# A change to a kernel

A Trainium2 kernel in Tile for eight cores. Each change is traced through the code before it is run; then its result is given, and at the end why.

## The reference

~~~python
import jax, jax.numpy as jnp
from jax import lax
import numpy as np
D_MODEL = 2048
BATCH = 1
SEQ = 512
DEPTH = 1
D_A = D_MODEL // 2
HEAD_SIZE = 64
N_HEADS_A = D_A // HEAD_SIZE
LORA_W = 64
LORA_A = 64
D_B = D_MODEL // 2
CONV_GROUPS = 16
CONV_WIDTH = 3
N_BRANCH = 2
RMS_EPS = 1e-6
GN_EPS = 64e-5
COLS_A = 3 * D_A + LORA_W + LORA_A
OFF_ZA = COLS_A
OFF_B = OFF_ZA + D_A
OFF_GATE = OFF_B + 4 * D_B
N_IN = OFF_GATE + N_BRANCH * D_MODEL
kernel_name = "hybrid_rwkv7_shortconv_gated_merge"
def rms_norm(x, g):
    xf = x.astype(jnp.float32)
    y = xf * lax.rsqrt(jnp.mean(xf * xf, axis=-1, keepdims=True) + RMS_EPS)
    return (y * g.astype(jnp.float32)).astype(x.dtype)
def shift_time(u, n):
    return jnp.pad(u, ((0, 0), (n, 0), (0, 0)))[:, : u.shape[1]]
def wkv7_scan(r, decay, k, v, kk, b):
    def step(S, inp):
        r_t, w_t, k_t, v_t, kk_t, b_t = inp
        sa = jnp.einsum('bhvk,bhk->bhv', S, -kk_t)
        S = (S * w_t[:, :, None, :]
             + sa[..., None] * b_t[:, :, None, :]
             + v_t[..., None] * k_t[:, :, None, :])
        y_t = jnp.einsum('bhvk,bhk->bhv', S, r_t)
        return S, y_t
    xs = (jnp.swapaxes(r, 0, 1), jnp.swapaxes(decay, 0, 1), jnp.swapaxes(k, 0, 1),
          jnp.swapaxes(v, 0, 1), jnp.swapaxes(kk, 0, 1), jnp.swapaxes(b, 0, 1))
    bsz, _, nh, n = r.shape
    S0 = jnp.zeros((bsz, nh, n, n), jnp.float32)
    _, y = lax.scan(step, S0, xs)
    return jnp.swapaxes(y, 0, 1)
def rwkv7_mix(pa, w0, w2, a0, a2, k_k, k_a, r_k, lnx_g, lnx_b):
    bsz, t, _ = pa.shape
    pa = pa.astype(jnp.float32)
    r = pa[..., :D_A]
    k = pa[..., D_A:2 * D_A]
    v = pa[..., 2 * D_A:3 * D_A]
    xw = pa[..., 3 * D_A:3 * D_A + LORA_W]
    xa = pa[..., 3 * D_A + LORA_W:]
    f = lambda p: p.astype(jnp.float32)
    w_log = -jax.nn.softplus(-(f(w0) + jnp.tanh(xw) @ f(w2))) - 0.5
    decay = jnp.exp(-jnp.exp(w_log))
    a = jax.nn.sigmoid(f(a0) + xa @ f(a2))
    hs = (bsz, t, N_HEADS_A, HEAD_SIZE)
    kk = (k * f(k_k)).reshape(hs)
    kk = kk / jnp.maximum(jnp.sqrt(jnp.sum(kk * kk, axis=-1, keepdims=True)), 1e-12)
    k = k * (1.0 + (a - 1.0) * f(k_a))
    r_h, k_h, v_h = r.reshape(hs), k.reshape(hs), v.reshape(hs)
    b_h = kk * a.reshape(hs)
    y = wkv7_scan(r_h, decay.reshape(hs), k_h, v_h, kk, b_h)
    mu = jnp.mean(y, axis=-1, keepdims=True)
    var = jnp.mean(jnp.square(y - mu), axis=-1, keepdims=True)
    y = ((y - mu) * lax.rsqrt(var + GN_EPS)).reshape(bsz, t, D_A) * f(lnx_g) + f(lnx_b)
    bonus = jnp.sum(r_h * k_h * f(r_k), axis=-1, keepdims=True) * v_h
    return y + bonus.reshape(bsz, t, D_A)
def short_conv_mix(pb, conv_w):
    bg = pb[..., :D_B]
    cg = pb[..., D_B:2 * D_B]
    hb = pb[..., 2 * D_B:]
    u = cg * hb
    y = conv_w[0] * shift_time(u, 2) + conv_w[1] * shift_time(u, 1) + conv_w[2] * u
    return bg * y
def setup_float32(seed: int = 0) -> dict:
    key = jax.random.key(0)
    ks = jax.random.split(key, 24)
    L, D = DEPTH, D_MODEL
    nrm = lambda k, s, sc: jax.random.normal(k, s, jnp.float32) * sc
    return {
        "x": nrm(ks[0], (BATCH, SEQ, D), 1.0),
        "c": nrm(ks[1], (BATCH, D), 1.0),
        "ada_w": nrm(ks[2], (L, D, 3 * D), 0.5 * D ** -0.5),
        "ada_b": nrm(ks[3], (L, 3 * D), 0.01),
        "pre_gain": 1.0 + nrm(ks[4], (L, D), 0.05),
        "post_gain": 1.0 + nrm(ks[5], (L, D), 0.05),
        "w_in": nrm(ks[6], (L, D, N_IN), D ** -0.5),
        "mu_shift": jax.random.uniform(ks[7], (L, COLS_A), jnp.float32),
        "w0": nrm(ks[8], (L, D_A), 1.0),
        "w2": nrm(ks[9], (L, LORA_W, D_A), 0.5 * LORA_W ** -0.5),
        "a0": nrm(ks[10], (L, D_A), 0.5),
        "a2": nrm(ks[11], (L, LORA_A, D_A), 0.5 * LORA_A ** -0.5),
        "k_k": 0.85 + nrm(ks[12], (L, D_A), 0.05),
        "k_a": 1.0 + nrm(ks[13], (L, D_A), 0.05),
        "r_k": nrm(ks[14], (L, N_HEADS_A, HEAD_SIZE), 0.1),
        "lnx_gain": 1.0 + nrm(ks[15], (L, D_A), 0.05),
        "lnx_bias": nrm(ks[16], (L, D_A), 0.01),
        "conv_w": nrm(ks[17], (L, CONV_WIDTH, D_B), CONV_WIDTH ** -0.5),
        "p_a": nrm(ks[18], (L, D_A, D), D_A ** -0.5),
        "p_b": nrm(ks[19], (L, D_B, D), D_B ** -0.5),
        "w_out": nrm(ks[20], (L, D, D), D ** -0.5),
    }
def reference_float32(x, c, ada_w, ada_b, pre_gain, post_gain, w_in, mu_shift, w0, w2, a0, a2,
              k_k, k_a, r_k, lnx_gain, lnx_bias, conv_w, p_a, p_b, w_out):
    D = D_MODEL
    c_act = jax.nn.silu(c)
    for l in range(DEPTH):
        mod = c_act @ ada_w[l] + ada_b[l]
        shift = mod[:, None, :D]
        scale = mod[:, None, D:2 * D]
        gate = mod[:, None, 2 * D:]
        h = rms_norm(x, pre_gain[l]) * (1.0 + scale) + shift
        proj = h @ w_in[l]
        pa = proj[..., :COLS_A]
        pa = pa + (shift_time(pa, 1) - pa) * mu_shift[l]
        z_a = proj[..., OFF_ZA:OFF_B]
        pb = proj[..., OFF_B:OFF_B + 3 * D_B]
        z_b = proj[..., OFF_B + 3 * D_B:OFF_GATE]
        g_a = proj[..., OFF_GATE:OFF_GATE + D]
        g_b = proj[..., OFF_GATE + D:]
        y_a = rwkv7_mix(pa, w0[l], w2[l], a0[l], a2[l], k_k[l], k_a[l], r_k[l],
                        lnx_gain[l], lnx_bias[l]).astype(x.dtype)
        y_a = (y_a * jax.nn.silu(z_a)) @ p_a[l]
        y_b = (short_conv_mix(pb, conv_w[l]) * jax.nn.silu(z_b)) @ p_b[l]
        m = jax.nn.sigmoid(g_a) * y_a + jax.nn.sigmoid(g_b) * y_b
        o = m @ w_out[l]
        x = x + gate * rms_norm(o, post_gain[l])
    return x
_drawn_inputs = setup_float32
def setup_float32(seed=0):
    import zlib
    import numpy as np
    out = dict(_drawn_inputs(seed))
    spreads = {}
    factors = {'ada_b': 4.421,
     'post_gain': 3.69,
     'w2': 3.985,
     'k_k': 36.959,
     'k_a': 4.656,
     'lnx_gain': 6.495,
     'lnx_bias': 51.062}
    for name, (base, spread) in spreads.items():
        noise = np.random.default_rng([zlib.crc32(name.encode()), seed]).standard_normal(out[name].shape)
        drawn = base * np.exp(spread * noise) if base else spread * noise
        out[name] = __import__('jax').numpy.asarray(drawn.astype(out[name].dtype))
    for name, factor in factors.items():
        out[name] = (out[name] * factor).astype(out[name].dtype)
    return out
def setup_inputs():
    return {k: jnp.asarray(v).astype(jnp.bfloat16) for k, v in setup_float32(0).items()}
def reference(**inputs):
    out = reference_float32(**{k: v.astype(jnp.float32) for k, v in inputs.items()})
    return jax.tree.map(lambda v: v.astype(jnp.bfloat16), out)
~~~

## The kernel

This version passes the check below.

~~~python
import concourse.bass as bass
from concourse import mybir
BF = mybir.dt.bfloat16
F32 = mybir.dt.float32
ALU = mybir.AluOpType
ACT = mybir.ActivationFunctionType
AX = mybir.AxisListType
KAP = 0.6065306597126334
ALL = ("core_a", "core_b", "hbm")
G = [list(range(8))]
def input_shard_spec():
    s1 = (None, ALL)
    return {
        "x": (None, None, ALL),
        "pre_gain": s1, "post_gain": s1,
        "w0": s1, "a0": s1, "k_k": s1, "k_a": s1,
        "lnx_gain": s1, "lnx_bias": s1,
        "r_k": (None, ALL, None),
        "w2": (None, None, ALL), "a2": (None, None, ALL),
        "conv_w": (None, None, ALL),
        "p_a": (None, None, ALL), "p_b": (None, None, ALL), "w_out": (None, None, ALL),
    }
def kernel(tc, ins, outs):
    nc = tc.nc
    out = outs[0]
    V, S, P, T = nc.vector, nc.scalar, nc.gpsimd, nc.tensor
    pid = nc.sync.partition_id()
    with tc.sbuf_pool(name="sb", bufs=1) as sb, \
         tc.sbuf_pool(name="rf", bufs=11) as rf, \
         tc.sbuf_pool(name="rb", bufs=7) as rb, \
         tc.sbuf_pool(name="cj", bufs=4) as cj, \
         tc.psum_pool(name="pj", bufs=3) as pj, \
         tc.psum_pool(name="sc", bufs=4) as sc, \
         tc.psum_pool(name="sm", bufs=1) as sm, \
         tc.sbuf_pool(name="mr", bufs=2) as mr:
        def t_(shape, dt, name):
            return sb.tile(shape, dt, name=name)
        def f_(name):
            return rf.tile([128, 512], F32, name=name, tag="rf")
        def b_(name):
            return rb.tile([128, 512], BF, name=name, tag="rb")
        TAGS = {"P1": "ta", "P8": "ta", "N4t": "ta", "X3": "ta", "T1": "tb", "T4": "tb", "X1": "tb",
                "T2": "tc", "TD": "tc", "X2": "tc", "P2": "td", "NN": "td", "P4": "te", "N2": "te"}
        def c_(shape, dt, name):
            return cj.tile(shape, dt, name=name, tag=TAGS.get(name[:-1], name[:-1]))
        def pjt():
            return pj.tile([128, 512], F32, name="pjt")
        def sct(shape):
            return sc.tile(shape, F32, name="sct")
        def smt(shape):
            return sm.tile(shape, F32, name="smt")
        def after(a, b):
            tc.add_manual_dep(a.ins, b.ins.name, mybir.DependencyInfo(mybir.DependencyClass.NoSync, mybir.DependencyReason.SCHED_ONLY), reason="queue order")
            return a
        SY = nc.sync
        wv = ins["w_in"].rearrange("l (ko p) n -> p (l ko) n", p=128)
        av = ins["ada_w"].rearrange("l (ko p) n -> p (l ko) n", p=128)
        mu, ab = ins["mu_shift"], ins["ada_b"]
        crow = t_([16, 128], BF, "crow")
        arow = t_([10, 128], BF, "arow")
        prow = t_([14, 128], BF, "prow")
        xs = t_([128, 4, 256], BF, "xs")
        ada = sb.tile([128, 2, 16, 256], BF, name="ada", tag="big1")
        l2 = t_([128, 128], BF, "l2")
        S.dma_start(out=xs[:], in_=ins["x"].rearrange("b (j p) d -> p (b j) d", p=128))
        SY.dma_start(out=crow[:], in_=ins["c"].rearrange("b (k p) -> (b k) p", p=128))
        def adal(q, k0, k1):
            return SY.dma_start(out=ada[:, q, k0:k1], in_=av[:, k0:k1, bass.ds(pid * 256 + q * 2048, 256)])
        adal(1, 0, 8)
        adal(0, 0, 8)
        for q in range(3):
            SY.dma_start(out=arow[4 + 2 * q:6 + 2 * q, :], in_=ab[:, bass.ds(pid * 256 + q * 2048, 256)].rearrange("l (i p) -> (l i) p", p=128))
        SY.dma_start(out=arow[0:2, :], in_=ins["pre_gain"].rearrange("l (i p) -> (l i) p", p=128))
        SY.dma_start(out=arow[2:4, :], in_=ins["post_gain"].rearrange("l (i p) -> (l i) p", p=128))
        SY.dma_start(out=prow[7:10, :], in_=mu[:, 0:3072].rearrange("l (s c) -> (l s) c", s=3)[:, bass.ds(pid * 128, 128)])
        warm = t_([128, 1], F32, "warm")
        V.memset(warm[:], 0.0)
        S.activation(warm[:], warm[:], ACT.Tanh)
        W = {}
        gate = [None]
        wlk = sb.tile([128, 4, 16, 128], BF, name="wlk", tag="big3")
        def gated(d):
            if gate[0] is not None:
                tc.add_manual_dep(d.ins, gate[0].ins.name, mybir.DependencyInfo(mybir.DependencyClass.Sync, mybir.DependencyReason.DATA), reason="after gather")
        def ld(o, i):
            gated(SY.dma_start(out=o, in_=i))
        def wload(name, off, n, dst=None, dyn=True):
            W[name] = t_([128, 16, n], BF, "w_" + name) if dst is None else dst
            for kh in range(2):
                ks = slice(kh * 8, kh * 8 + 8)
                ld(W[name][:, ks, :], wv[:, ks, bass.ds(pid * n + off, n)] if dyn else wv[:, ks, off:off + n])
        mhalf = t_([128, 8], F32, "mhalf")
        P.memset(mhalf[:], -0.5)
        def rpow(o, i):
            return P.tensor_tensor(out=o, in0=i, in1=mhalf[:, 0:i.shape[-1]], op=ALU.pow)
        ones = t_([128, 128], BF, "ones")
        V.memset(ones[:], 1.0)
        def sel(o, i, pat, op, base, cm):
            P.affine_select(out=o, in_=i, pattern=pat, compare_op=op, fill=0.0, base=base, channel_multiplier=cm)
        ident = t_([128, 128], BF, "ident")
        sel(ident[:], ones[:], [[-1, 128]], ALU.is_equal, 0, 1)
        for i, n in enumerate(["w0", "a0", "k_k", "k_a"]):
            P.dma_start(out=prow[i:i + 1, :], in_=ins[n][:, :])
        P.dma_start(out=prow[4:5, :], in_=ins["r_k"].rearrange("l h n -> l (h n)"))
        one5 = t_([128, 512], BF, "one5")
        V.memset(one5[:], 1.0)
        par = t_([128, 64], F32, "par")
        pr = lambda i: par[:, i:i + 1]
        pp = smt([128, 16])
        T.matmul(pp[:], lhsT=crow[:], rhs=ident[0:16, 0:16], start=True, stop=True)
        cth = t_([128, 16], F32, "cth")
        S.activation(cth[:], pp[:], ACT.Tanh, scale=0.5)
        chalf = t_([128, 16], F32, "chalf")
        V.tensor_scalar(out=chalf[:], in0=pp[:], scalar1=0.5, scalar2=None, op0=ALU.mult)
        cact = t_([128, 16], BF, "cact")
        V.scalar_tensor_tensor(out=cact[:], in0=cth[:], scalar=1.0, in1=chalf[:], op0=ALU.add, op1=ALU.mult)
        mU = t_([128, 2, 256], BF, "mU")
        sel(mU[:, 1, 0:128], ones[:], [[1, 128]], ALU.is_gt, 0, -1)
        sel(mU[:, 1, 128:256], ones[:], [[1, 128]], ALU.is_ge, 0, -1)
        mL = t_([128, 128], BF, "mL")
        sel(mL[:], ones[:], [[-1, 128]], ALU.is_gt, 0, 1)
        def blockmask(o, i, b):
            n = 128 // b
            sel(o, i, [[-b, n], [0, b]], ALU.is_ge, 0, 1)
            sel(o, o, [[b, n], [0, b]], ALU.is_ge, b - 1, -1)
        b16 = t_([128, 8, 16], BF, "b16")
        blockmask(b16[:], ones[:].rearrange("p (n b) -> p n b", b=16), 16)
        b16f = b16[:].rearrange("p n b -> p (n b)")
        b64 = t_([128, 2, 64], BF, "b64")
        blockmask(b64[:], ones[:].rearrange("p (n b) -> p n b", b=64), 64)
        b64f = b64[:].rearrange("p n b -> p (n b)")
        class Gather:
            def __init__(self, dsts):
                self.dsts = dsts
                self.cm = tc.collective(replica_groups=G, shared_outs=dsts, sems=len(dsts))
                self.cc = self.cm.__enter__()
                self.n = 0
            def __call__(self, dst, src, **pattern):
                cc, sem = self.cc, self.cc.sems[self.n]
                self.n += 1
                inc = cc.remote_dma_broadcast_einops(dst, src, remote_sem=sem, **(pattern or {"repeat": "R p f -> S p R f"}))
                cc.wait_inc(sem, inc, acquire=[dst])
                if self.n == len(self.dsts):
                    self.cm.__exit__(None, None, None)
        def ss_finish(g, tag):
            n = g.shape[-1]
            tot = t_([128, n], F32, "sst" + tag)
            V.tensor_reduce(out=tot[:], in_=g[:].rearrange("p r f -> p f r"), axis=AX.X, op=ALU.add)
            last = V.tensor_scalar(out=tot[:], in0=tot[:], scalar1=1.0 / 2048, scalar2=1e-6, op0=ALU.mult, op1=ALU.add)
            rs = t_([128, n], F32, "ssr" + tag)
            return rs, last, rpow(rs[:], tot[:])
        ssx = t_([128, 4], F32, "ssx")
        junk = t_([128, 256], BF, "junk")
        for j in (0, 2):
            S.activation(junk[:], xs[:, j], ACT.Square, accum_out=ssx[:, j:j + 1])
        junk2 = t_([128, 256], BF, "junk2")
        for j in (1, 3):
            gate[0] = V.scalar_tensor_tensor(out=junk2[:], in0=xs[:, j], scalar=1.0, in1=xs[:, j], op0=ALU.mult, op1=ALU.mult, accum_out=ssx[:, j:j + 1])
        for q, k0, k1 in ((1, 8, 16), (0, 8, 14), (0, 14, 16)):
            gated(adal(q, k0, k1))
        wl = t_([128, 2, 128], BF, "wl")
        ld(wl[:], wv[:, bass.ds(pid * 2, 2), 3072:3200])
        wload("k", 1024, 128, wlk[:, 1])
        hTt = sb.tile([128, 2, 8, 512], BF, name="hT", tag="big2")
        hT = [hTt[:, i] for i in range(2)]
        ssg = t_([128, 8, 4], F32, "ssgx")
        lpg = t_([128, 8, 65], BF, "lpg")
        lg = t_([128, 8, 64], BF, "lg")
        ag = Gather([ssg[:], hT[0], lpg[:], hT[1], lg[:]])
        ag(ssg[:], ssx[:])
        rsx, epsx, powx = ss_finish(ssg, "x")
        dg = sb.tile([128, 1040], BF, name="dg", tag="xr")[:, 0:512].rearrange("p (j c) -> p j c", j=4)
        for j in range(4):
            V.tensor_scalar(out=dg[:, j], in0=ident[:], scalar1=rsx[:, j:j + 1], scalar2=None, op0=ALU.mult)
        pp1 = smt([128, 10])
        T.matmul(pp1[:], lhsT=arow[:], rhs=ident[0:10, 0:10], start=True, stop=True)
        apar = t_([128, 10], F32, "apar")
        V.tensor_copy(apar[:], pp1[:])
        xps = [pj.tile([128, 2, 256], F32, name="pjt") for _ in range(2)]
        for j in range(4):
            for i in range(2):
                lastx = T.matmul(xps[j // 2][:, i, (j % 2) * 128:(j % 2) * 128 + 128], lhsT=xs[:, j, i * 128:(i + 1) * 128], rhs=dg[:, j], start=True, stop=True)
        mod = smt([128, 4])
        first = True
        for q, k0, k1 in ((1, 0, 8), (0, 0, 8), (1, 8, 16), (0, 8, 14), (0, 14, 16)):
                for i in range(2):
                    for k in range(k0, k1):
                        c = 2 * q + i
                        T.matmul(mod[:, c:c + 1], lhsT=ada[:, q, k, i * 128:(i + 1) * 128], rhs=cact[:, k:k + 1],
                                 start=first, stop=(k == 15), skip_group_check=True)
                        first = False
        modb = t_([128, 4], F32, "modb")
        after(V.tensor_add(modb[:], mod[:], apar[:, 4:8]), epsx)
        V.scalar_tensor_tensor(out=modb[:, 2:4], in0=modb[:, 2:4], scalar=1.0, in1=apar[:, 0:2], op0=ALU.add, op1=ALU.mult)
        hm = sb.tile([128, 2, 512], BF, name="hm", tag="hmm")
        for i in range(2):
            S.activation(hm[:, i, 0:256], xps[0][:, i], ACT.Identity, scale=modb[:, 2 + i:3 + i], bias=modb[:, i:i + 1])
            gate[0] = V.tensor_scalar(out=hm[:, i, 256:512], in0=xps[1][:, i], scalar1=modb[:, 2 + i:3 + i], scalar2=modb[:, i:i + 1], op0=ALU.mult, op1=ALU.add)
        P.dma_start(out=prow[5:6, :], in_=ins["lnx_gain"][:, :])
        P.dma_start(out=prow[6:7, :], in_=ins["lnx_bias"][:, :])
        P.dma_start(out=prow[10:11, :], in_=mu[:, 3072:3200])
        P.dma_start(out=prow[11:14, :], in_=ins["conv_w"].rearrange("l w c -> (l w) c"))
        pl = smt([128, 512])
        for i in range(2):
            T.matmul(pl[:], lhsT=wl[:, i], rhs=hm[:, i], start=(i == 0), stop=(i == 1))
        lpart = t_([128, 8, 65], BF, "lpart")
        V.memset(lpart[:, 0, 0:1], 0.0)
        S.copy(lpart[:, :, 1:65], pl[:].rearrange("p (q t) -> p q t", q=8))
        V.tensor_copy(lpart[:, 1:8, 0], pl[:, 63:511:64])
        ag(hT[0], hm[:, 0])
        ag(lpg[:], lpart[:], rearrange="R p S f -> S p R f")
        ag(hT[1], hm[:, 1])
        trig = ag.cc.triggers[-1]
        after(P.dma_start(out=l2[0:64, :], in_=ins["w2"].rearrange("l k c -> (l k) c")), trig)
        after(P.dma_start(out=l2[64:128, :], in_=ins["a2"].rearrange("l k c -> (l k) c")), trig)
        after(P.tensor_mul(mU[:, 0, 0:128], mU[:, 1, 0:128], b16f), trig)
        after(P.tensor_copy(mU[:, 0, 128:256], mU[:, 1, 128:256]), trig)
        mL2 = t_([128, 2, 128], BF, "mL2")
        after(P.tensor_mul(mL2[:, 0], mL[:], b16f), trig)
        after(P.tensor_sub(mL2[:, 1], mL[:], mL2[:, 0]), trig)
        b2 = t_([128, 2], BF, "b2")
        after(P.tensor_copy(b2[:], b64[:, :, 0]), trig)
        b2f = t_([128, 2], F32, "b2f")
        after(P.tensor_copy(b2f[:], b64[:, :, 0]), trig)
        pp2 = smt([128, 14])
        after(T.matmul(pp2[:], lhsT=prow[:], rhs=ident[0:14, 0:14], start=True, stop=True), lastx)
        par = t_([128, 14], F32, "par")
        after(V.tensor_copy(par[:], pp2[:]), gate[0])
        pr = lambda i: par[:, i:i + 1]
        dv = t_([128, 12], F32, "dv")
        V.tensor_scalar(out=dv[:, 0:4], in0=par[:, 7:11], scalar1=-1.0, scalar2=1.0, op0=ALU.mult, op1=ALU.add)
        V.tensor_scalar(out=dv[:, 4:6], in0=par[:, 0:2], scalar1=0.5, scalar2=None, op0=ALU.mult)
        V.tensor_scalar(out=dv[:, 6:7], in0=pr(3), scalar1=0.5, scalar2=None, op0=ALU.mult)
        V.tensor_scalar(out=dv[:, 7:8], in0=pr(3), scalar1=-0.5, scalar2=1.0, op0=ALU.mult, op1=ALU.add)
        V.tensor_scalar(out=dv[:, 8:11], in0=par[:, 4:7], scalar1=0.25, scalar2=None, op0=ALU.mult)
        rkm = t_([128, 128], BF, "rkm")
        V.tensor_scalar(out=rkm[:], in0=b64f, scalar1=dv[:, 8:9], scalar2=None, op0=ALU.mult)
        def proj(name, c0=0, t0=0, n=512, behind=None, halves=False, hook=None):
            ps = pj.tile([128, n], F32, name="pjt")
            order = [(r, i) for i in range(2) for r in range(8)] if halves else [(r, i) for r in range(8) for i in range(2)]
            for q, (r, i) in enumerate(order):
                mm_ = T.matmul(ps[:], lhsT=W[name][:, 2 * r + i, c0:c0 + 128], rhs=hT[i][:, r, t0:t0 + n], start=(q == 0), stop=(q == 15))
                if behind is not None:
                    after(mm_, behind)
                    behind = None
                if hook is not None and q == hook[0]:
                    behind = hook[1](mm_)
            proj.last = mm_
            return ps
        def shifted(name, mi, ps=None, new=f_, behind=None):
            if ps is None:
                ps = proj(name, behind=behind)
            tmp = f_("tmp_" + name)
            shifted.tmp = S.activation(tmp[:], ps[:], ACT.Identity, scale=dv[:, mi:mi + 1])
            o = new("sh_" + name)
            V.tensor_copy(o[:, 0:1], tmp[:, 0:1])
            shifted.out = V.scalar_tensor_tensor(out=o[:, 1:512], in0=ps[:, 0:511], scalar=pr(7 + mi), in1=tmp[:, 1:512], op0=ALU.mult, op1=ALU.add)
            return o
        r4 = lambda ap: ap.rearrange("p (j t) -> p j t", j=4)
        psl = t_([128, 65], F32, "psl")
        V.tensor_reduce(out=psl[:], in_=lpg[:].rearrange("p s t -> p t s"), axis=AX.X, op=ALU.add)
        ltm = t_([128, 64], F32, "ltm")
        S.activation(ltm[:], psl[:, 1:65], ACT.Identity, scale=dv[:, 3:4])
        lmy = t_([128, 64], BF, "lmy")
        V.scalar_tensor_tensor(out=lmy[:], in0=psl[:, 0:64], scalar=pr(10), in1=ltm[:], op0=ALU.mult, op1=ALU.add)
        gate[0] = S.activation(lmy[0:64], lmy[0:64], ACT.Tanh)
        wload("r", 0, 128, wlk[:, 2])
        wload("v", 2048, 128, wlk[:, 3])
        OB = 4224
        wc = sb.tile([128, 4, 16, 128], BF, name="wc", tag="wc")
        wload("cg", OB + 1024, 128, wc[:, 0])
        wload("hb", OB + 2048, 128, wc[:, 1])
        wload("zb", OB + 3072, 128, wc[:, 2])
        wload("bg", OB, 128, wc[:, 3])
        wload("za", 3200, 128)
        adg = sb.tile([128, 16, 256], BF, name="adg", tag="w2")
        ld(adg[:], av[:, :, bass.ds(pid * 256 + 4096, 256)])
        wload("gb", 8320 + 2048, 256)
        wload("ga", 8320, 256)
        pb_w = t_([128, 8, 256], BF, "pb_w")
        ld(pb_w[:], ins["p_b"].rearrange("l (k p) n -> p (l k) n", p=128))
        pa_w = t_([128, 8, 256], BF, "pa_w")
        ld(pa_w[:], ins["p_a"].rearrange("l (k p) n -> p (l k) n", p=128))
        wo = sb.tile([128, 16, 256], BF, name="wo", tag="w2")
        ld(wo[:], ins["w_out"].rearrange("l (k p) n -> p (l k) n", p=128))
        ag(lg[:], lmy[:])
        lgf = lg[:].rearrange("p r t -> p (r t)")
        pz = []
        def decay_rows(mm):
            for h in (0, 64):
                pz.append(sct([128, 512]))
                last = T.matmul(pz[-1][:], lhsT=l2[h:h + 64], rhs=lgf[h:h + 64], start=True, stop=True)
                if h == 0:
                    after(last, mm)
            return last
        psk = proj("k", halves=True, hook=(11, decay_rows))
        psz, psa = pz
        psr = proj("r", behind=proj.last)
        lastr = proj.last
        thw = f_("thw")
        S.activation(thw[:], psz[:], ACT.Tanh, scale=0.5, bias=dv[:, 4:5])
        tha = f_("tha")
        S.activation(tha[:], psa[:], ACT.Tanh, scale=0.5, bias=dv[:, 5:6])
        E = t_([128, 513], F32, "E")
        P.memset(E[:, 0:1], 0.0)
        V.tensor_tensor_scan(out=E[:, 1:513], data0=thw[:], data1=one5[:], initial=0.0, op0=ALU.add, op1=ALU.add)
        kx = shifted("k", 1, psk)
        ksq = b_("ksq")
        ksqi = S.activation(ksq[:], kx[:], ACT.Square, scale=pr(2))
        pn = smt([128, 4, 2])
        for j in range(4):
            lastn = after(T.matmul(pn[:, j], lhsT=ksq[:, j * 128:(j + 1) * 128], rhs=b2[:], start=True, stop=True), lastr)
        rn8 = t_([128, 8], F32, "rn8")
        V.tensor_scalar(out=rn8[:], in0=pn[:].rearrange("p a b -> p (a b)"), scalar1=1e-24, scalar2=None, op0=ALU.max)
        rnb = t_([128, 8], BF, "rnb")
        rpow(rnb[:], rn8[:])
        rnx = b_("rnx")
        V.tensor_copy(rnx[:].rearrange("p (a c) -> p a c", c=64), rnb[:].unsqueeze(2).to_broadcast([128, 8, 64]))
        mid = E[:, 64:513:128]
        midb = mid.unsqueeze(2).to_broadcast([128, 4, 128])
        Fm = f_("Fm")
        V.tensor_tensor(out=r4(Fm[:]), in0=r4(E[:, 1:513]), in1=midb, op=ALU.subtract)
        Fp = f_("Fp")
        V.tensor_tensor(out=r4(Fp[:]), in0=r4(E[:, 0:512]), in1=midb, op=ALU.subtract)
        xneg = f_("xneg")
        S.activation(xneg[:], Fm[:], ACT.Exp, scale=KAP / 2)
        xprv = f_("xprv")
        S.activation(xprv[:], Fp[:], ACT.Exp, scale=-KAP / 2)
        xpos = f_("xpos")
        S.activation(xpos[:], Fm[:], ACT.Exp, scale=-KAP / 2)
        dl = t_([128, 4], F32, "dl")
        V.tensor_sub(dl[:, 0:3], E[:, 192:513:128], E[:, 64:448:128])
        S.activation(dl[:, 0:3], dl[:, 0:3], ACT.Exp, scale=-KAP / 2)
        Bp = t_([128, 4, 2, 128], BF, "Bp")
        Kp = t_([128, 4, 2, 128], BF, "Kp")
        AR = t_([128, 4, 2, 128], BF, "AR")
        fac = f_("fac")
        S.activation(fac[:], tha[:], ACT.Identity, scale=dv[:, 6:7], bias=dv[:, 7:8])
        k2 = f_("k2")
        V.tensor_mul(k2[:], kx[:], fac[:])
        Kc = b_("Kc")
        V.tensor_mul(Kc[:], k2[:], xneg[:])
        rx = shifted("r", 0, psr)
        V.tensor_mul(AR[:, :, 1, :], r4(rx[:]), r4(xpos[:]))
        for h in range(2):
            S.activation(Kp[:, :, h, :], r4(Kc[:]), ACT.Identity, scale=b2f[:, h:h + 1])
        rn = sct([128, 512])
        def norm_rows(mm):
            for j in range(4):
                last = after(T.matmul(rn[:, j * 128:(j + 1) * 128], lhsT=rnx[:, j * 128:(j + 1) * 128], rhs=ident[:], start=True, stop=True), mm)
            return last
        psv = proj("v", behind=lastn, hook=(11, norm_rows))
        kk = f_("kk")
        V.scalar_tensor_tensor(out=kk[:], in0=kx[:], scalar=pr(2), in1=rn[:], op0=ALU.mult, op1=ALU.mult)
        V.scalar_tensor_tensor(out=AR[:, :, 0, :], in0=r4(kk[:]), scalar=-0.5, in1=r4(xprv[:]), op0=ALU.mult, op1=ALU.mult)
        bb = f_("bb")
        V.scalar_tensor_tensor(out=bb[:], in0=tha[:], scalar=1.0, in1=kk[:], op0=ALU.add, op1=ALU.mult)
        Bc = b_("Bc")
        V.tensor_mul(Bc[:], bb[:], xneg[:])
        for h in range(2):
            S.activation(Bp[:, :, h, :], r4(Bc[:]), ACT.Identity, scale=b2f[:, h:h + 1])
        vb = shifted("v", 2, psv, b_)
        rkb = b_("rkb")
        P.tensor_mul(rkb[:], rx[:], k2[:])
        pbn = smt([128, 512])
        T.matmul(pbn[:], lhsT=rkm[:], rhs=rkb[:], start=True, stop=True)
        bonT = t_([128, 512], BF, "bonT")
        V.tensor_tensor(out=bonT[:], in0=pbn[:], in1=vb[:], op=ALU.mult)
        ident2 = ident[:].unsqueeze(1).to_broadcast([128, 2, 128])
        Xq = {}
        def scan_tile(j):
            n = lambda s: s + str(j)
            js = slice(j * 128, (j + 1) * 128)
            X0 = c_([128, 2, 128], BF, n("X0"))
            tk = t_([128, 3, 128], BF, n("tk"))
            pt = sct([128, 4, 128])
            T.matmul(pt[:, 0], lhsT=AR[:, j, 0, :], rhs=ident[:], start=True, stop=True)
            T.matmul(pt[:, 1], lhsT=Bc[:, js], rhs=ident[:], start=True, stop=True)
            T.matmul(pt[:, 2], lhsT=Kc[:, js], rhs=ident[:], start=True, stop=True)
            T.matmul(pt[:, 3], lhsT=vb[:, js], rhs=ident[:], start=True, stop=True)
            S.copy(tk[:], pt[:, 1:4])
            S.copy(X0[:, :, 0:64], pt[:, 0].rearrange("p (h c) -> p h c", h=2))
            yield
            MX = t_([128, 2, 2, 256], BF, n("MX"))
            MB, MK = MX[:, :, 0], MX[:, :, 1]
            ARj = AR[:, j].rearrange("p a t -> p (a t)")
            for h in range(2):
                pm = sct([128, 2, 256])
                T.matmul(pm[:, 0], lhsT=Bp[:, j, h], rhs=ARj, start=True, stop=True)
                T.matmul(pm[:, 1], lhsT=Kp[:, j, h], rhs=ARj, start=True, stop=True)
                V.tensor_tensor(out=MX[:, h], in0=pm[:], in1=mU[:], op=ALU.mult)
            yield
            PM = c_([128, 2, 2, 128], BF, n("PM"))
            p3 = sct([128, 1, 2, 128])
            T.matmul(p3[:].rearrange("p a h t -> p (a h t)"), lhsT=AR[:, j, 0, :], rhs=Bp[:, j].rearrange("p h t -> p (h t)"), start=True, stop=True)
            V.tensor_tensor(out=PM[:], in0=p3[:].to_broadcast([128, 2, 2, 128]), in1=mL2[:].unsqueeze(2).to_broadcast([128, 2, 2, 128]), op=ALU.mult)
            P1, Mo = PM[:, 0], PM[:, 1]
            P1t = MB[:, :, 0:128]
            yield
            p4 = sct([128, 2, 64])
            for h in range(2):
                T.matmul(p4[:, h], lhsT=MK[:, h, 0:128], rhs=tk[:, 2, 64 * h:64 * h + 64], start=True, stop=True)
            S.copy(X0[:, :, 64:128], p4[:])
            yield
            T1 = c_([128, 2, 128], BF, n("T1"))
            V.tensor_tensor(out=T1[:], in0=P1t, in1=ident2, op=ALU.add)
            def square(Pn, Pt, nm, eng):
                ps = sct([128, 2, 2, 128])
                for h in range(2):
                    T.matmul(ps[:, 0, h], lhsT=Pt[:, h], rhs=Pn[:, h], start=True, stop=True)
                    T.matmul(ps[:, 1, h], lhsT=Pn[:, h], rhs=Pt[:, h], start=True, stop=True)
                o = c_([128, 2, 2, 128], BF, n(nm))
                (S.copy if eng == 0 else V.tensor_copy)(o[:], ps[:])
                return o[:, 0], o[:, 1]
            def one(L, R, nm, eng, addT=None):
                ps = sct([128, 2, R.shape[-1]])
                for h in range(2):
                    T.matmul(ps[:, h], lhsT=L[:, h], rhs=R[:, h], start=True, stop=True)
                o = c_([128, 2, R.shape[-1]], BF, n(nm))
                if addT is not None:
                    V.tensor_tensor(out=o[:], in0=ps[:], in1=addT, op=ALU.add)
                else:
                    (S.copy if eng == 0 else V.tensor_copy)(o[:], ps[:])
                return o[:]
            P2, P2t = square(P1, P1t, "P2", 0)
            yield
            P4, P4t = square(P2, P2t, "P4", 0)
            yield
            T2 = one(P2, T1[:], "T2", 1, T1[:])
            yield
            P8 = one(P4t, P4, "P8", 0)
            yield
            T4 = one(P4, T2, "T4", 1, T2)
            yield
            TD = one(P8, T4, "TD", 1, T4)
            yield
            ps = sct([128, 2, 2, 128])
            for h in range(2):
                T.matmul(ps[:, 0, h], lhsT=TD[:, h], rhs=Mo[:, h], start=True, stop=True)
                T.matmul(ps[:, 1, h], lhsT=Mo[:, h], rhs=TD[:, h], start=True, stop=True)
            NN = c_([128, 2, 2, 128], BF, n("NN"))
            S.copy(NN[:], ps[:])
            N1, N1t = NN[:, 0], NN[:, 1]
            yield
            N2, N2t = square(N1, N1t, "N2", 0)
            yield
            N4t = one(N2, N2t, "N4t", 0)
            yield
            X1 = one(TD, X0[:], "X1", 1)
            yield
            X2 = one(N4t, X1, "X2", 1, X1)
            yield
            X3 = one(N2t, X2, "X3", 1, X2)
            yield
            ps = sct([128, 2, 128])
            for h in range(2):
                T.matmul(ps[:, h], lhsT=N1t[:, h], rhs=X3[:, h], start=True, stop=True)
            Xf = t_([128, 2, 2, 64], BF, n("Xf"))
            V.tensor_tensor(out=Xf[:].rearrange("p a h c -> p h a c"), in0=ps[:].rearrange("p h (a c) -> p h a c", a=2), in1=X3.rearrange("p h (a c) -> p h a c", a=2), op=ALU.add)
            yield
            pg = sct([128, 128])
            T.matmul(pg[:], lhsT=Xf[:, 0].rearrange("p h c -> p (h c)"), rhs=tk[:, 0], start=True, stop=True)
            Gt = t_([128, 128], BF, n("Gt"))
            V.tensor_tensor(out=Gt[:], in0=pg[:], in1=b64f, op=ALU.mult)
            yield
            pq = sct([128, 128])
            for h in range(2):
                T.matmul(pq[64 * h:64 * h + 64], lhsT=Xf[:, 0, h], rhs=MB[:, h, 128:256], start=True, stop=True)
            Qt = t_([128, 128], BF, n("Qt"))
            V.tensor_tensor(out=Qt[:], in0=pq[:], in1=AR[:, j, 1, :], op=ALU.add)
            Xq[j] = (Xf, Gt, Qt, MB, MK, tk)
        gens = [scan_tile(j) for j in range(4)]
        live = list(gens)
        while live:
            for g in list(live):
                try:
                    next(g)
                except StopIteration:
                    live.remove(g)
        yt = []
        Sm = None
        for j in range(4):
            Xf, Gt, Qt, MB, MK, tk = Xq[j]
            py = sct([128, 128])
            for h in range(2):
                hs = slice(64 * h, 64 * h + 64)
                T.matmul(py[:, hs], lhsT=MK[:, h, 128:256], rhs=tk[:, 2, hs], start=(h == 0), stop=False, skip_group_check=True)
                T.matmul(py[:, hs], lhsT=MB[:, h, 128:256], rhs=Xf[:, 1, h], start=False, stop=(j == 0 and h == 1), skip_group_check=True)
            if j > 0:
                T.matmul(py[:], lhsT=Qt[:], rhs=Sm[:], start=False, stop=True, skip_group_check=True)
            st6 = c_([128, 2, 6], F32, "st%d" % j)
            mv = t_([128, 2, 2], F32, "mv%d" % j)
            for h in range(2):
                V.bn_stats(out=st6[:, h], in_=py[:, 64 * h:64 * h + 64])
                V.bn_aggr(out=mv[:, h], in_=st6[:, h])
            V.tensor_scalar(out=mv[:, :, 1], in0=mv[:, :, 1], scalar1=64e-5, scalar2=None, op0=ALU.add)
            rv = t_([128, 2], F32, "rv%d" % j)
            rpow(rv[:], mv[:, :, 1])
            yn = t_([128, 128], BF, "yn%d" % j)
            nm = t_([128, 2], F32, "nm%d" % j)
            V.scalar_tensor_tensor(out=nm[:], in0=mv[:, :, 0], scalar=-1.0, in1=rv[:], op0=ALU.mult, op1=ALU.mult)
            for h in range(2):
                hs = slice(64 * h, 64 * h + 64)
                S.activation(yn[:, hs], py[:, hs], ACT.Identity, scale=rv[:, h:h + 1], bias=nm[:, h:h + 1])
            yt.append(yn)
            if j < 3:
                pS = sct([128, 128])
                T.matmul(pS[:], lhsT=tk[:, 0], rhs=Xf[:, 1].rearrange("p h c -> p (h c)"), start=True, stop=False)
                T.matmul(pS[:], lhsT=tk[:, 1], rhs=tk[:, 2], start=False, stop=(j == 0))
                if j > 0:
                    T.matmul(pS[:], lhsT=ident[:], rhs=Sm[:], start=False, stop=False)
                    T.matmul(pS[:], lhsT=Gt[:], rhs=Sm[:], start=False, stop=True)
                Sm = t_([128, 128], BF, "Sm%d" % j)
                V.scalar_tensor_tensor(out=Sm[:], in0=pS[:], scalar=dl[:, j:j + 1], in1=b64f, op0=ALU.mult, op1=ALU.mult)
        PIECES = [(0, 128), (128, 128), (256, 128), (384, 128)]
        u = t_([128, 514], F32, "u")
        P.memset(u[:, 0:2], 0.0)
        ygt = sb.tile([128, 8, 1024], BF, name="ygt", tag="big1")
        mgt = sb.tile([128, 8, 1024], BF, name="mgt", tag="big3")
        mmt = sb.tile([128, 1024], BF, name="mmt", tag="hmm")
        os_ = t_([128, 4, 256], F32, "os")
        sso = t_([128, 4], F32, "sso")
        def silu2(name, t0, n):
            ps = proj(name, 0, t0, n)
            th = f_("th_" + name)
            S.activation(th[:, 0:n], ps[:], ACT.Tanh, scale=0.5)
            o = b_("si_" + name)
            V.scalar_tensor_tensor(out=o[:, 0:n], in0=th[:, 0:n], scalar=1.0, in1=ps[:], op0=ALU.add, op1=ALU.mult)
            return o
        gp = t_([128, 256], F32, "gp")
        def gate_row():
            pgt = smt([128, 2])
            for i in range(2):
                for k in range(16):
                    T.matmul(pgt[:, i:i + 1], lhsT=adg[:, k, i * 128:(i + 1) * 128], rhs=cact[:, k:k + 1], start=(i + k == 0), stop=(k == 15), skip_group_check=True)
            gch = t_([128, 2], F32, "gch")
            V.tensor_add(gch[:], pgt[:], apar[:, 8:10])
            V.tensor_mul(gch[:], gch[:], apar[:, 2:4])
            gd = t_([128, 2, 128], BF, "gd")
            for i in range(2):
                V.tensor_scalar(out=gd[:, i], in0=ident[:], scalar1=gch[:, i:i + 1], scalar2=None, op0=ALU.mult)
            pgp = smt([128, 256])
            T.matmul(pgp[:], lhsT=ones[:], rhs=gd[:].rearrange("p i c -> p (i c)"), start=True, stop=True)
            S.copy(gp[:], pgp[:])
        def conv(t0, n):
            pcg = proj("cg", 0, t0, n)
            cg = f_("cg")
            S.copy(cg[:, 0:n], pcg[:])
            phb = proj("hb", 0, t0, n)
            V.tensor_mul(u[:, 2 + t0:2 + t0 + n], phb[:], cg[:, 0:n])
            c1 = f_("c1")
            S.activation(c1[:, 0:n], u[:, 2 + t0:2 + t0 + n], ACT.Identity, scale=pr(13))
            V.scalar_tensor_tensor(out=c1[:, 0:n], in0=u[:, 1 + t0:1 + t0 + n], scalar=pr(12), in1=c1[:, 0:n], op0=ALU.mult, op1=ALU.add)
            V.scalar_tensor_tensor(out=c1[:, 0:n], in0=u[:, t0:t0 + n], scalar=pr(11), in1=c1[:, 0:n], op0=ALU.mult, op1=ALU.add)
            zb = silu2("zb", t0, n)
            pbg = proj("bg", 0, t0, n)
            V.scalar_tensor_tensor(out=c1[:, 0:n], in0=c1[:, 0:n], scalar=0.25, in1=pbg[:], op0=ALU.mult, op1=ALU.mult)
            yms = []
            for p0, pn in PIECES:
                ym = t_([128, 2, pn], BF, "ym%d" % p0)
                V.tensor_mul(ym[:, 1], c1[:, p0:p0 + pn], zb[:, p0:p0 + pn])
                yms.append(ym)
            return yms, silu2("za", t0, n)
        def ya(t0, n, ym, za):
            pc = sct([128, n])
            for j in range(t0 // 128, (t0 + n) // 128):
                T.matmul(pc[:, j * 128 - t0:(j + 1) * 128 - t0], lhsT=yt[j][:], rhs=ident[:], start=True, stop=True)
            yw = mr.tile([128, n], F32, name="yw", tag="mt")
            V.scalar_tensor_tensor(out=yw[:], in0=pc[:], scalar=dv[:, 9:10], in1=bonT[:, t0:t0 + n], op0=ALU.mult, op1=ALU.add)
            V.scalar_tensor_tensor(out=ym[:, 0], in0=yw[:], scalar=dv[:, 10:11], in1=za[:, t0:t0 + n], op0=ALU.add, op1=ALU.mult)
            yg = ygt[:, :, 2 * t0:2 * t0 + 2 * n]
            agt(yg, ym[:].rearrange("p a t -> p (a t)"))
        def gates(t0, n):
            th = []
            for g in ("gb", "ga"):
                th.append([])
                for i in range(2):
                    ps = proj(g, i * 128, t0, n)
                    tg = t_([128, n], BF, "tg_%s%d_%d" % (g, i, t0))
                    S.activation(tg[:], ps[:], ACT.Tanh, scale=0.5)
                    th[-1].append(tg)
            return th
        def merge(t0, n, th, o):
            mm = mmt[:, 2 * t0:2 * t0 + 2 * n]
            for i in range(2):
                parts = []
                for a, wt, g in ((1, pb_w, th[0][i]), (0, pa_w, th[1][i])):
                    ps = sct([128, n])
                    for r in range(8):
                        T.matmul(ps[:], lhsT=wt[:, r, i * 128:(i + 1) * 128], rhs=ygt[:, r, 2 * t0 + a * n:2 * t0 + (a + 1) * n], start=(r == 0), stop=(r == 7))
                    tmp = mr.tile([128, n], F32, name="mt%d" % a, tag="mt")
                    V.scalar_tensor_tensor(out=tmp[:, 0:n], in0=g[:, o:o + n], scalar=1.0, in1=ps[:], op0=ALU.add, op1=ALU.mult)
                    parts.append(tmp)
                V.tensor_add(mm[:, i * n:(i + 1) * n], parts[0][:, 0:n], parts[1][:, 0:n])
            agt(mgt[:, :, 2 * t0:2 * t0 + 2 * n], mm)
        def outp(j):
            ps = sct([128, 256])
            p0, pn = [p for p in PIECES if p[0] <= j * 128 < p[0] + p[1]][0]
            for k in range(16):
                r, i = k // 2, k % 2
                c = 2 * p0 + i * pn + j * 128 - p0
                T.matmul(ps[:], lhsT=mgt[:, r, c:c + 128], rhs=wo[:, k], start=(k == 0), stop=(k == 15))
            S.activation(junk[:], ps[:], ACT.Square, accum_out=sso[:, j:j + 1])
            return ps
        def gated_o(j, ps):
            return V.tensor_tensor(out=os_[:, j], in0=ps[:], in1=gp[:], op=ALU.mult)
        res = sb.tile([128, 1040], BF, name="res", tag="xr")[:, 0:1024].rearrange("p (j c) -> p j c", j=4)
        rg = sb.tile([128, 8, 1024], BF, name="rg", tag="wc")
        FIN = [(0, 1), (1, 2), (2, 3), (3, 4)]
        def send_ss(f):
            j0, j1 = FIN[f]
            agt(sgs[f][:], sso[:, j0:j1])
        def rstd(f):
            return ss_finish(sgs[f], "o%d" % f)[0]
        def finish(f, rso):
            j0, j1 = FIN[f]
            for j in range(j0, j1):
                last = V.scalar_tensor_tensor(out=res[:, j], in0=os_[:, j], scalar=rso[:, j - j0:j - j0 + 1], in1=xs[:, j], op0=ALU.mult, op1=ALU.add)
            agt(rg[:, :, j0 * 256:j1 * 256], res[:, j0:j1].rearrange("p j c -> p (j c)"))
            for j in range(j0, j1):
                SY.dma_start(out=out[0, j * 128:(j + 1) * 128, :].rearrange("p (r c) -> p r c", r=8), in_=rg[:, :, j * 256:(j + 1) * 256])
            return last
        sgs = [t_([128, 8, b - a], F32, "ssg%d" % a) for a, b in FIN]
        rgs = [rg[:, :, a * 256:b * 256] for a, b in FIN]
        agt = Gather([t[:, :, 2 * t0:2 * t0 + 2 * n] for t in (ygt, mgt) for t0, n in PIECES] + [t[:] for t in sgs] + rgs)
        yms, za = conv(0, 512)
        th0 = gates(0, 256)
        gate_row()
        for (t0, n), ym in zip(PIECES, yms):
            ya(t0, n, ym, za)
        th1 = gates(256, 256)
        merge(0, 128, th0, 0)
        merge(128, 128, th0, 128)
        merge(256, 128, th1, 0)
        po = outp(0)
        gated_o(0, po)
        send_ss(0)
        r0 = rstd(0)
        merge(384, 128, th1, 128)
        last = finish(0, r0)
        po = outp(1)
        after(gated_o(1, po), last)
        send_ss(1)
        r1 = rstd(1)
        po = outp(2)
        send_ss(2)
        last = finish(1, r1)
        after(gated_o(2, po), last)
        r2 = rstd(2)
        po = outp(3)
        send_ss(3)
        last = finish(2, r2)
        after(gated_o(3, po), last)
        finish(3, rstd(3))
~~~

## The check

Each version is built for the chip and then run in the instruction-level simulator with its race detector on. The run must end, and the outputs must be finite and agree with the reference within bounds. A version can fail by a data race, a semaphore race, a deadlock, NaN or inf, wrong values, a read of memory that it has not written, or a refusal by the build. The simulator fills memory that was never written with NaN and refuses most reads of bytes that still belong to an earlier tile. Tile gives a tile its slot at its first write; tiles of one tag take their slots in the order in which the code first writes them, while other ready work may be reordered; a deadlock over slots is found when the kernel is built.

## Change 1, to the kernel above

~~~diff
--- before.py
+++ after.py
@@ -26,7 +26,7 @@
     V, S, P, T = nc.vector, nc.scalar, nc.gpsimd, nc.tensor
     pid = nc.sync.partition_id()
     with tc.sbuf_pool(name="sb", bufs=1) as sb, \
-         tc.sbuf_pool(name="rf", bufs=11) as rf, \
+         tc.sbuf_pool(name="rf", bufs=4) as rf, \
          tc.sbuf_pool(name="rb", bufs=7) as rb, \
          tc.sbuf_pool(name="cj", bufs=4) as cj, \
          tc.psum_pool(name="pj", bufs=3) as pj, \
@@ -169,7 +169,7 @@
         ag = Gather([ssg[:], hT[0], lpg[:], hT[1], lg[:]])
         ag(ssg[:], ssx[:])
         rsx, epsx, powx = ss_finish(ssg, "x")
-        dg = sb.tile([128, 1040], BF, name="dg", tag="xr")[:, 0:512].rearrange("p (j c) -> p j c", j=4)
+        dg = t_([128, 4, 128], BF, "dg")
         for j in range(4):
             V.tensor_scalar(out=dg[:, j], in0=ident[:], scalar1=rsx[:, j:j + 1], scalar2=None, op0=ALU.mult)
         pp1 = smt([128, 10])
@@ -285,6 +285,7 @@
         ld(wo[:], ins["w_out"].rearrange("l (k p) n -> p (l k) n", p=128))
         ag(lg[:], lmy[:])
         lgf = lg[:].rearrange("p r t -> p (r t)")
+        pt8 = sb.tile([128, 8, 512], F32, name="pt8", tag="pt")
         pz = []
         def decay_rows(mm):
             for h in (0, 64):
@@ -297,9 +298,9 @@
         psz, psa = pz
         psr = proj("r", behind=proj.last)
         lastr = proj.last
-        thw = f_("thw")
+        thw = pt8[:, 0]
         S.activation(thw[:], psz[:], ACT.Tanh, scale=0.5, bias=dv[:, 4:5])
-        tha = f_("tha")
+        tha = pt8[:, 1]
         S.activation(tha[:], psa[:], ACT.Tanh, scale=0.5, bias=dv[:, 5:6])
         E = t_([128, 513], F32, "E")
         P.memset(E[:, 0:1], 0.0)
@@ -318,15 +319,15 @@
         V.tensor_copy(rnx[:].rearrange("p (a c) -> p a c", c=64), rnb[:].unsqueeze(2).to_broadcast([128, 8, 64]))
         mid = E[:, 64:513:128]
         midb = mid.unsqueeze(2).to_broadcast([128, 4, 128])
-        Fm = f_("Fm")
+        Fm = pt8[:, 2]
         V.tensor_tensor(out=r4(Fm[:]), in0=r4(E[:, 1:513]), in1=midb, op=ALU.subtract)
-        Fp = f_("Fp")
+        Fp = pt8[:, 3]
         V.tensor_tensor(out=r4(Fp[:]), in0=r4(E[:, 0:512]), in1=midb, op=ALU.subtract)
-        xneg = f_("xneg")
+        xneg = pt8[:, 4]
         S.activation(xneg[:], Fm[:], ACT.Exp, scale=KAP / 2)
-        xprv = f_("xprv")
+        xprv = pt8[:, 5]
         S.activation(xprv[:], Fp[:], ACT.Exp, scale=-KAP / 2)
-        xpos = f_("xpos")
+        xpos = pt8[:, 6]
         S.activation(xpos[:], Fm[:], ACT.Exp, scale=-KAP / 2)
         dl = t_([128, 4], F32, "dl")
         V.tensor_sub(dl[:, 0:3], E[:, 192:513:128], E[:, 64:448:128])
@@ -334,9 +335,9 @@
         Bp = t_([128, 4, 2, 128], BF, "Bp")
         Kp = t_([128, 4, 2, 128], BF, "Kp")
         AR = t_([128, 4, 2, 128], BF, "AR")
-        fac = f_("fac")
+        fac = pt8[:, 0]
         S.activation(fac[:], tha[:], ACT.Identity, scale=dv[:, 6:7], bias=dv[:, 7:8])
-        k2 = f_("k2")
+        k2 = pt8[:, 7]
         V.tensor_mul(k2[:], kx[:], fac[:])
         Kc = b_("Kc")
         V.tensor_mul(Kc[:], k2[:], xneg[:])
@@ -350,10 +351,10 @@
                 last = after(T.matmul(rn[:, j * 128:(j + 1) * 128], lhsT=rnx[:, j * 128:(j + 1) * 128], rhs=ident[:], start=True, stop=True), mm)
             return last
         psv = proj("v", behind=lastn, hook=(11, norm_rows))
-        kk = f_("kk")
+        kk = pt8[:, 2]
         V.scalar_tensor_tensor(out=kk[:], in0=kx[:], scalar=pr(2), in1=rn[:], op0=ALU.mult, op1=ALU.mult)
         V.scalar_tensor_tensor(out=AR[:, :, 0, :], in0=r4(kk[:]), scalar=-0.5, in1=r4(xprv[:]), op0=ALU.mult, op1=ALU.mult)
-        bb = f_("bb")
+        bb = pt8[:, 3]
         V.scalar_tensor_tensor(out=bb[:], in0=tha[:], scalar=1.0, in1=kk[:], op0=ALU.add, op1=ALU.mult)
         Bc = b_("Bc")
         V.tensor_mul(Bc[:], bb[:], xneg[:])
@@ -518,8 +519,8 @@
         ygt = sb.tile([128, 8, 1024], BF, name="ygt", tag="big1")
         mgt = sb.tile([128, 8, 1024], BF, name="mgt", tag="big3")
         mmt = sb.tile([128, 1024], BF, name="mmt", tag="hmm")
-        os_ = t_([128, 4, 256], F32, "os")
-        sso = t_([128, 4], F32, "sso")
+        osf = t_([128, 4, 129], F32, "osf")
+        osb = osf[:].rearrange("p j c -> p (j c)").bitcast(BF).rearrange("p (j c) -> p j c", j=4)
         def silu2(name, t0, n):
             ps = proj(name, 0, t0, n)
             th = f_("th_" + name)
@@ -600,30 +601,27 @@
                 r, i = k // 2, k % 2
                 c = 2 * p0 + i * pn + j * 128 - p0
                 T.matmul(ps[:], lhsT=mgt[:, r, c:c + 128], rhs=wo[:, k], start=(k == 0), stop=(k == 15))
-            S.activation(junk[:], ps[:], ACT.Square, accum_out=sso[:, j:j + 1])
-            return ps
-        def gated_o(j, ps):
-            return V.tensor_tensor(out=os_[:, j], in0=ps[:], in1=gp[:], op=ALU.mult)
-        res = sb.tile([128, 1040], BF, name="res", tag="xr")[:, 0:1024].rearrange("p (j c) -> p j c", j=4)
-        rg = sb.tile([128, 8, 1024], BF, name="rg", tag="wc")
-        FIN = [(0, 1), (1, 2), (2, 3), (3, 4)]
-        def send_ss(f):
-            j0, j1 = FIN[f]
-            agt(sgs[f][:], sso[:, j0:j1])
-        def rstd(f):
-            return ss_finish(sgs[f], "o%d" % f)[0]
-        def finish(f, rso):
-            j0, j1 = FIN[f]
-            for j in range(j0, j1):
-                last = V.scalar_tensor_tensor(out=res[:, j], in0=os_[:, j], scalar=rso[:, j - j0:j - j0 + 1], in1=xs[:, j], op0=ALU.mult, op1=ALU.add)
-            agt(rg[:, :, j0 * 256:j1 * 256], res[:, j0:j1].rearrange("p j c -> p (j c)"))
-            for j in range(j0, j1):
-                SY.dma_start(out=out[0, j * 128:(j + 1) * 128, :].rearrange("p (r c) -> p r c", r=8), in_=rg[:, :, j * 256:(j + 1) * 256])
-            return last
-        sgs = [t_([128, 8, b - a], F32, "ssg%d" % a) for a, b in FIN]
-        rgs = [rg[:, :, a * 256:b * 256] for a, b in FIN]
-        agt = Gather([t[:, :, 2 * t0:2 * t0 + 2 * n] for t in (ygt, mgt) for t0, n in PIECES] + [t[:] for t in sgs] + rgs)
+            S.activation(junk[:], ps[:], ACT.Square, accum_out=osf[:, j, 128:129])
+            V.tensor_tensor(out=osb[:, j, 0:256], in0=ps[:], in1=gp[:], op=ALU.mult)
+            agt(ogf[:, :, j * 129:(j + 1) * 129], osf[:, j])
+        og = sb.tile([128, 8, 1032], BF, name="og", tag="wc")
+        ogf = og[:].rearrange("p r c -> p (r c)").bitcast(F32).rearrange("p (r c) -> p r c", r=8)
+        xg = sb.tile([128, 8, 1024], BF, name="xg", tag="pt")
+        def finish(j, res):
+            rso = ss_finish(ogf[:, :, j * 129 + 128:j * 129 + 129], "o%d" % j)[0]
+            ov = og[:, :, j * 258:j * 258 + 256]
+            xv = xg[:, :, j * 256:(j + 1) * 256]
+            rv = res[:, j].rearrange("p (r c) -> p r c", r=8)
+            V.scalar_tensor_tensor(out=rv[:, 0:3], in0=ov[:, 0:3], scalar=rso[:], in1=xv[:, 0:3], op0=ALU.mult, op1=ALU.add)
+            for a, b in ((3, 5), (5, 8)):
+                S.activation(rv[:, a:b], ov[:, a:b], ACT.Identity, scale=rso[:])
+            for a, b in ((3, 5), (5, 8)):
+                V.tensor_tensor(out=rv[:, a:b], in0=rv[:, a:b], in1=xv[:, a:b], op=ALU.add)
+            for q, a, b in ((SY, 0, 1280), (SY, 1280, 2048)) if j == 3 else ((SY, 0, 2048),):
+                q.dma_start(out=out[0, j * 128:(j + 1) * 128, a:b], in_=res[:, j, a:b])
+        agt = Gather([xg[:]] + [t[:, :, 2 * t0:2 * t0 + 2 * n] for t in (ygt, mgt) for t0, n in PIECES] + [ogf[:, :, j * 129:(j + 1) * 129] for j in range(4)])
         yms, za = conv(0, 512)
+        agt(xg[:], xs[:].rearrange("p j c -> p (j c)"))
         th0 = gates(0, 256)
         gate_row()
         for (t0, n), ym in zip(PIECES, yms):
@@ -632,23 +630,13 @@
         merge(0, 128, th0, 0)
         merge(128, 128, th0, 128)
         merge(256, 128, th1, 0)
-        po = outp(0)
-        gated_o(0, po)
-        send_ss(0)
-        r0 = rstd(0)
+        outp(0)
         merge(384, 128, th1, 128)
-        last = finish(0, r0)
-        po = outp(1)
-        after(gated_o(1, po), last)
-        send_ss(1)
-        r1 = rstd(1)
-        po = outp(2)
-        send_ss(2)
-        last = finish(1, r1)
-        after(gated_o(2, po), last)
-        r2 = rstd(2)
-        po = outp(3)
-        send_ss(3)
-        last = finish(2, r2)
-        after(gated_o(3, po), last)
-        finish(3, rstd(3))
+        res = sb.tile([128, 4, 2048], BF, name="res", tag="big1")
+        outp(1)
+        finish(0, res)
+        outp(2)
+        finish(1, res)
+        outp(3)
+        finish(2, res)
+        finish(3, res)
~~~

### Trace

1. The diff, hunk by hunk.
 - `rf` goes from 11 slots to 4 (2048 B each).
 - `dg` leaves tag `xr` for its own [128,4,128] BF tile.
 - `pt8` [128,8,512] F32 is added under tag `pt`. `thw, tha, Fm, Fp, xneg, xprv, xpos` become rows 0..6, `fac` row 0 again, `k2` row 7, `kk` row 2 again and `bb` row 3 again.
 - `os_`/`sso` become `osf` [128,4,129] F32 with a BF view `osb`.
 - `outp` writes `osf`/`osb` and gathers row j into `ogf`. `og` takes tag `wc` and `xg` tag `pt`; `finish` works on all 2048 columns.
 - `Gather` now lists 13 destinations, and `xs` is gathered after `conv`.
 - The tail is reordered, with `res` [128,4,2048] BF under tag `big1`.

2. Space, per partition. `rf` gives back 7 × 2048 = 14336 B, `xr` 2080, `os`/`sso` 4096 plus a pad, and the `sgs` tiles about 128. Added are `pt` 16384, `dg` 1024, `osf` 2064 and 128 for `wc` (8·1032·2 = 16512 against 16384). `res` is 4·2048·2 = 16384, equal to `ygt` and `ada` in `big1`. The sum falls by about 1 KiB, so room is not the problem.

3. Can four `rf` slots lock? First writes in code order: `tmp_k`, `sh_k`, `tmp_r`, `sh_r` fill the four. `tmp_v` is fifth and needs one back. `tmp_k` is last read by `shifted.out = V.scalar_tensor_tensor(...)` for k, which needs only `psk`, so that slot returns without `tmp_v`. Afterwards `sh_k` frees at `kk`, and `sh_r` at `P.tensor_mul(rkb[:], rx[:], k2[:])`. `kk` does not need `tmp_v`: it needs `rn`, whose inputs come from `ksq`. In the conv phase `cg`, `c1`, `th_zb`, `th_za` number four, and `cg` is dead after `u`. No cycle forms.

4. Row reuse inside `pt8`. Does `fac` in row 0 destroy a live `thw`? `thw` is read only by `V.tensor_tensor_scan(... data0=thw[:] ...)`, earlier in the code; Tile records the write-after-read on the bytes and makes ScalarE wait. `kk` over `Fm`: `Fm` is read by the `xneg` and `xpos` exponentials, both traced earlier. `bb` over `Fp`: its one reader is `xprv`. `tha` (row 1) is read by `fac` and `bb` and never overwritten. `xneg` row 4 lasts to `Bc`, `xprv` row 5 to `AR[:, :, 0, :]`, `xpos` row 6 to `AR[:, :, 1, :]`, `k2` row 7 to `rkb`. Each name is written before its first read, with shape [128,512], so `r4` still divides.

5. `xg` takes the `pt` slot once `pt8` is finished. Its last readers are `Bc` and `rkb`, all traced before `agt = Gather(...)`. A peer's write lands there, so the receiver has to signal first. The listed destinations and their former tenants are `big1` (`ada`, last read for `mod`), `big3` (`wlk`: k, r, v), `wc` (cg, hb, zb, bg) and `pt`. The latest of these reads are in `conv(0, 512)`. Would one readiness signal covering all destinations hang? The first send, `agt(xg[:], xs[:]...)`, stands after `yms, za = conv(0, 512)`, so every former tenant is read out without needing a send. The collective's interior is not printed.

6. Counting sends. `xg` 1, `ya` 4, `merge` 4, `outp` 4: 13, equal to the list 1 + 4 + 4 + 4. `sems=len(dsts)` gives 13 and the exit fires on the send in `outp(3)`. Send 9 (index 8) is `outp(0)`, while list entry 8 is the last `mgt` piece. Is that a mismatch? The semaphore is chosen by `cc.sems[self.n]` and waited with the same `inc` and `acquire=[dst]`, so each send has its own semaphore whichever destination it names.

7. Packing. `osf` holds 516 words; as BF it is 1032, split in 4 rows of 258. `osb[:, j, 0:256]` covers words 0..127 of row j, and `accum_out=osf[:, j, 128:129]` is word 128. They do not overlap and together fill the row, so the send of `osf[:, j]` (129 words) reads nothing unwritten. On the receiving side word column j·129 is BF column j·258: for j=0 0..255, for j=3 774..1029, with sums at word 515, the last of 516. `ov = og[:, :, j * 258:j * 258 + 256]` agrees. Starts are at multiples of 516 B, aligned for both dtypes, as the Trainium skill's SBUF page demands of an operand start. A pair of finite bf16 seen as a word has a finite exponent, so no NaN pattern appears.

8. Operands. `osb` is written by VectorE from one PSUM input (`ps`) and SBUF `gp`, legal under the Trainium skill's PSUM page, which allows a VectorE instruction at most one PSUM tensor input. ScalarE and VectorE both read `ps`; Tile serialises two engines on one bank. In `finish`, `rso` is [128,1] F32, and in-place `rv[:, a:b]` is the same address for input and output with in1 in another tile.

9. Values. `ss_finish` receives [128,8,1], reduces r to [128,1], then multiplies by 1/2048, adds 1e-6 and raises to -0.5. `rv[p, r, c]` = `og` from core r times `rso`, plus `xg` row r, columns j·256+c, which is core r's `xs[:, j, c]`. This is column 256r + c, matching the former output layout. VectorE covers r 0..2; ScalarE then VectorE cover 3..4 and 5..7: eight in all. `o*gate` is rounded to bf16 once more before scaling, about 2^-9 relative, on the order of the output's own rounding. The final j=3 DMAs split at 1280 = 5·256 and cover 2048; other j use one DMA.

10. `res` in `big1` after `ygt`. `ygt` is last read by `merge(384, 128, th1, 128)`, traced before `res` is made, and its four pieces have all been awaited by the matmuls of the four merges. Could a hold until the collective's exit lock `finish(0, res)`? The exit needs `outp(3)`, whose inputs are `mgt`, `wo`, `gp` and `sct` slots released by its own engines' reads; none reads `res`. Even then the remaining work can be placed. No peer writes `ygt` after its four sends.

11. The removed `after(...)` edges were scheduling-only. PSUM tiles in `outp` are released by the Square and the multiply, independent of `finish`.

12. Nothing found breaks. The riskiest new access is the peers' write of `xg` over `pt8`; it is closed by the `Gather` list naming `xg[:]` and by every `pt8` reader preceding it. What remains uncertain is unprinted collective and bitcast handling. The forecast is a pass.

Verdict before the run: it passes the check (chance of passing: 80 in 100).

### Result

The version passed the check.

## Why change 1 passed

A near version produced NaN or inf:

~~~text
concourse.bass_interp.WorkerFailure: Worker process crashed during simulation: 1 (exit code 1), 3 (exit code 1), 6 (exit code 1), 8 (exit code 1)
Worker 1 raised bass_rust.NonfiniteError: osf_1040 has 1 nan elements, 0.0030281007751937986%
(The other workers' errors are in this exception's `raised`, and on stderr.)
~~~

From that version to this one:

~~~diff
--- before.py
+++ after.py
@@ -604,5 +604,5 @@
             S.activation(junk[:], ps[:], ACT.Square, accum_out=osf[:, j, 128:129])
             V.tensor_tensor(out=osb[:, j, 0:256], in0=ps[:], in1=gp[:], op=ALU.mult)
-            agt(og[:, :, j * 258:(j + 1) * 258], osb[:, j])
+            agt(ogf[:, :, j * 129:(j + 1) * 129], osf[:, j])
         og = sb.tile([128, 8, 1032], BF, name="og", tag="wc")
         ogf = og[:].rearrange("p r c -> p (r c)").bitcast(F32).rearrange("p (r c) -> p r c", r=8)
@@ -620,5 +620,5 @@
             for q, a, b in ((SY, 0, 1280), (SY, 1280, 2048)) if j == 3 else ((SY, 0, 2048),):
                 q.dma_start(out=out[0, j * 128:(j + 1) * 128, a:b], in_=res[:, j, a:b])
-        agt = Gather([xg[:]] + [t[:, :, 2 * t0:2 * t0 + 2 * n] for t in (ygt, mgt) for t0, n in PIECES] + [og[:, :, j * 258:(j + 1) * 258] for j in range(4)])
+        agt = Gather([xg[:]] + [t[:, :, 2 * t0:2 * t0 + 2 * n] for t in (ygt, mgt) for t0, n in PIECES] + [ogf[:, :, j * 129:(j + 1) * 129] for j in range(4)])
         yms, za = conv(0, 512)
         agt(xg[:], xs[:].rearrange("p j c -> p (j c)"))
~~~

The riskiest spot is the packed row: 256 bf16 products and one fp32 sum of squares share 129 words, so a bf16 read of the sum's word shows its two halves as numbers, and the low half is arbitrary mantissa bits. `agt(ogf[:, :, j * 129:(j + 1) * 129], osf[:, j])` keeps it right. Read as fp32, word 128 is the sum itself, and each of words 0..127 takes its exponent from the upper bf16 of a pair, which is finite.

The near version sent `osb[:, j]`, 258 bf16 per partition. Its message names `osf_1040` with 1 NaN at 0.0030281%, which is 1 in 33024 = 128 · 258. That is the bf16 view, since the fp32 row has 128 · 129 = 16512 elements. By elimination the element is 256, the low half of the sum, since this version sends the same bytes and ends with finite outputs, so the products and the sum are finite. It holds mantissa bits that look like a NaN whenever bits 14..7 are all ones and bits 6..0 are not all zero. Workers 1, 3, 6 and 8 crashed, and only worker 1's error is printed; a fault on some cores only would suit bits that depend on data.

The deciding rule follows from the message's element count and the two runs: the simulator tests what a send reads as numbers of the operand's dtype. Both versions carry the same bytes. `finish` reads products only through `ov` (256 columns of each 258) and the sum only through `ogf`, so no later read views the sum as bf16.

On a chip. No chip run of this version is shown, and a pass in the simulator leaves that open.

The trace in hindsight. The forecast was right. Step 7 decided it: it found that `osb[:, j, 0:256]` and word 128 fill the row, and stated that "A pair of finite bf16 seen as a word has a finite exponent", the property that the near version lacked in the other direction. Step 12 named the peers' write of `xg` over `pt8` as riskiest, rather than the packed row. Step 5 left the collective's interior unread, and step 10's "Even then the remaining work can be placed" was a guess; the pass settles both for the simulator, along with step 12's doubt about the bitcast.

To carry over. When a change packs two dtypes into one buffer and sends it whole, check which dtype the sending view has: each word must be finite in that dtype, and the low half of an fp32 value read as bf16 need not be.
